# A change to a kernel

A Trainium2 kernel in Tile. Each change is traced through the code before it is run; then its result is given, and at the end why.

## The inputs

From the reference program:

~~~python
D_MODEL = 1024
BATCH = 1
SEQ = 1024
DEPTH = 1
D_RNN = D_MODEL
RNN_HEADS = 8
RNN_BLOCK = D_RNN // RNN_HEADS
RNN_CONV = 4
RG_C = 8.0
ATT_HEADS = 8
HEAD_DIM = 128
ATT_WIDTH = ATT_HEADS * HEAD_DIM
Q_BLOCK = 128
D_FF = 3 * D_MODEL
FFN_CONV = 3
EPS = 1e-6
IN_SPLITS = (D_RNN, D_RNN, ATT_WIDTH, ATT_WIDTH, ATT_WIDTH, D_MODEL, D_MODEL)
D_IN = sum(IN_SPLITS)
kernel_name = "hybrid_rglru_stickbreak_adaln_convffn"
_drawn_inputs = setup_inputs
def setup_inputs(seed: int = 0) -> dict:
    key = jax.random.key(seed)
    ks = jax.random.split(key, 24)
    n = jax.random.normal
    L, D = DEPTH, D_MODEL
    u = jax.random.uniform(ks[10], (L, D_RNN), minval=0.9, maxval=0.999)
    a0 = u ** (1.0 / RG_C)
    lam = jnp.log(a0) - jnp.log1p(-a0)
    return {
        "x": n(ks[0], (BATCH, SEQ, D), jnp.float32),
        "c": n(ks[1], (BATCH, D), jnp.float32),
        "ada_w": n(ks[2], (L, D, 6 * D), jnp.float32) * (0.5 * D ** -0.5),
        "ada_b": n(ks[3], (L, 6 * D), jnp.float32) * 0.01,
        "norm1_g": 1.0 + 0.05 * n(ks[4], (L, D), jnp.float32),
        "w_in": n(ks[5], (L, D, D_IN), jnp.float32) * D ** -0.5,
        "conv_w": n(ks[6], (L, RNN_CONV, D_RNN), jnp.float32) * RNN_CONV ** -0.5,
        "conv_b": n(ks[7], (L, D_RNN), jnp.float32) * 0.01,
        "rg_wa": n(ks[8], (L, RNN_HEADS, RNN_BLOCK, RNN_BLOCK), jnp.float32) * RNN_BLOCK ** -0.5,
        "rg_ba": n(ks[9], (L, D_RNN), jnp.float32) * 0.01,
        "rg_wx": n(ks[11], (L, RNN_HEADS, RNN_BLOCK, RNN_BLOCK), jnp.float32) * RNN_BLOCK ** -0.5,
        "rg_bx": n(ks[12], (L, D_RNN), jnp.float32) * 0.01,
        "rg_lambda": lam.astype(jnp.float32),
        "q_norm_g": 1.0 + 0.05 * n(ks[13], (L, HEAD_DIM), jnp.float32),
        "k_norm_g": 1.0 + 0.05 * n(ks[14], (L, HEAD_DIM), jnp.float32),
        "w_out": n(ks[15], (L, D, D), jnp.float32) * D ** -0.5,
        "norm2_g": 1.0 + 0.05 * n(ks[16], (L, D), jnp.float32),
        "ffn_up": n(ks[17], (L, D, 2 * D_FF), jnp.float32) * D ** -0.5,
        "ffn_conv_w": n(ks[18], (L, FFN_CONV, 2 * D_FF), jnp.float32) * FFN_CONV ** -0.5,
        "ffn_conv_b": n(ks[19], (L, 2 * D_FF), jnp.float32) * 0.01,
        "ffn_down": n(ks[20], (L, D_FF, D), jnp.float32) * D_FF ** -0.5,
    }
def setup_inputs(seed=0):
    import zlib
    import numpy as np
    out = dict(_drawn_inputs(seed))
    spreads = {}
    factors = {'ada_b': 2.856,
     'conv_b': 5.451,
     'rg_ba': 64.0,
     'rg_bx': 25.317,
     'q_norm_g': 8.0,
     'k_norm_g': 8.0,
     'ffn_conv_b': 8.0}
    for name, (base, spread) in spreads.items():
        noise = np.random.default_rng([zlib.crc32(name.encode()), seed]).standard_normal(out[name].shape)
        drawn = base * np.exp(spread * noise) if base else spread * noise
        out[name] = __import__('jax').numpy.asarray(drawn.astype(out[name].dtype))
    for name, factor in factors.items():
        out[name] = (out[name] * factor).astype(out[name].dtype)
    return out
~~~

## The kernel

This version passes the check below. Parts that the changes do not touch are left out, as marked.

~~~python
import math
from contextlib import ExitStack
import concourse.bass as bass
import concourse.tile as tile
from concourse import mybir
from concourse._compat import with_exitstack
from concourse.masks import make_identity
F32 = mybir.dt.float32
F32R = mybir.dt.float32r
I32 = mybir.dt.int32
BF16 = mybir.dt.bfloat16
AF = mybir.ActivationFunctionType
ALU = mybir.AluOpType
P = 128
S = 1024
D = 1024
NB = D // P
H2 = 512
HEADS = 8
DFF = 3072
NF = DFF // P
GRP = 6
EPS = 1e-6
RG_C = 8.0
COLS = [("g1", 8), ("cb", 8), ("ba", 8), ("bx", 8), ("lam", 8), ("g2", 8), ("gq", 1), ("gk", 1), ("cw", 32),
        ("ab", 48), ("fb", 48), ("fw", 144)]
BUFS = {"raw": 2, "wh": 4, "wl": 4, "pre": 4, "beta": 3, "sg": 4}
WHOLE = (5, 7)
AHEAD = 2000
@with_exitstack
def trunk(ctx, tc, x, x_t, c, cols, ada_t, w_in, rg_w, w_out, ffn_up, ffn_down, out):
# ... lines 32 to 38 left out
    cst = ctx.enter_context(tc.tile_pool(name="cst", bufs=1))
    A = ctx.enter_context(tc.tile_pool(name="A", bufs=32))
    B = ctx.enter_context(tc.tile_pool(name="B", bufs=8))
    W = ctx.enter_context(tc.tile_pool(name="W", bufs=2))
    def atile(name):
        return A.tile([P, H2], F32R, tag="a", name=name)
    def btile(name):
        return B.tile([P, S], F32, tag="b", name=name)
    def lo_of(out_, full, hi_):
        return tt(out=out_, in0=full, in1=hi_.bitcast(F32), op=ALU.subtract)
    ident = cst.tile([P, P], F32, name="ident")
    make_identity(nc, ident)
    sel = W.tile([P, 4, P], F32, tag="raw", name="sel").rearrange("p k m -> p (k m)")[:, :256].rearrange("p (a b) -> p a b", a=16)
# ... lines 52 to 54 left out
    selr = cst.tile([P, 16, 16], F32R, name="selr")
    nc.vector.tensor_copy(selr, sel)
    par = cst.tile([P, sum(k for _, k in COLS)], F32, name="par")
    nc.sync.dma_start(par, cols)
    mod = cst.tile([P, 48], F32, name="mod")
# ... lines 60 to 63 left out
    def col(name, j=0, k=1):
        return par[:, first[name] + j:first[name] + j + k]
    one = ExitStack()
    pp = one.enter_context(tc.tile_pool(name="m1p", bufs=1, space=bass.MemoryType.PSUM))
    cb = one.enter_context(tc.tile_pool(name="cb", bufs=1)).tile([P, D], F32, name="cb")
    gqs = cst.tile([P, 1], F32, name="gqs")
    def rsqrt(pool, src, p, n, scale, name):
        m = pool.tile([P, n], F32, tag="rs_m", name=name + "m", bufs=1)[:p]
        y = pool.tile([P, n], I32, tag="rs_y", name=name + "y", bufs=1)[:p]
        r = pool.tile([P, n], F32, tag="rs_r", name=name + "r", bufs=1)[:p]
        t = pool.tile([P, n], F32, tag="rs_t", name=name + "t", bufs=1)[:p]
# ... lines 75 to 78 left out
        for _ in range(3):
# ... lines 80 to 86 left out
    s1 = cst.tile([P, NB], F32, name="s1")
    s2 = cst.tile([P, NB], F32, name="s2")
    sp8 = cst.tile([P, NB], F32, name="sp8")
    nsp8 = cst.tile([P, NB], F32, name="nsp8")
    m1 = one.enter_context(tc.tile_pool(name="m1", bufs=1))
    def wsplit(w, j, n, name, ahead=AHEAD, lo_eng=None):
        kk = 4 // n
        parts = []
        with tc.high_priority(offset=ahead):
            for i in range(NB // kk):
                raw = W.tile([P, kk, n * P], F32, tag="raw", name=f"{name}r{i}", bufs=2)
                for b in range(n):
                    nc.sync.dma_start(raw[:, :, b * P:(b + 1) * P], w[j + b, :, kk * i:kk * i + kk, :])
                wh = W.tile([P, kk, n * P], F32R, tag="wh", name=f"{name}h{i}", bufs=4)
                wl = W.tile([P, kk, n * P], F32R, tag="wl", name=f"{name}l{i}", bufs=4)
                nc.scalar.copy(wh, raw)
                (lo_eng or nc.vector).tensor_tensor(out=wl, in0=raw, in1=wh.bitcast(F32), op=ALU.subtract)
                parts.append((wh, wl))
        return parts
    def dot(t, n):
        stt(out=t, in0=t, scalar=1.0, in1=cb, op0=ALU.mult, op1=ALU.mult, accum_out=mod[:, n:n + 1])
    def modulate(t, n):
        dot(t, n)
        tt(out=mod[:, n:n + 1], in0=mod[:, n:n + 1], in1=col("ab", n), op=ALU.add)
    def halves(t, hf):
        return t[:, hf * H2:(hf + 1) * H2]
    def gemm(acc, parts, hi, lo, hfs, ks=range(NB)):
        for k in ks:
            wh, wl = parts[k // 4]
            for i, (w, r) in enumerate(((wh, hi), (wh, lo), (wl, hi))):
                for hf in hfs:
                    mm(acc[hf], w[:, k % 4], r[k][hf], start=(k == 0 and i == 0), stop=(k == NB - 1 and i == 2))
    ab1 = cst.tile([P, NB], F32, name="ab1")
    nc.vector.tensor_scalar_add(ab1, col("ab", 8, 8), 1.0)
    ada_rows = ada_t.rearrange("(n p) k -> n p k", p=P)
    def load_modulation(j):
        if j == 0:
            both = m1.tile([P, 2, D], F32, tag="vh", name="ada0")
# ... lines 125 to 127 left out
        elif j % 3 < 2:
            both = m1.tile([P, 2, D], F32, tag=("vh", "vl")[j % 3], name=f"ada{j}")
            nc.sync.dma_start(both, ada_t.rearrange("(n p) k -> p n k", p=P)[:, j:j + 9:8, :])
            sh, sc = both[:, 0], both[:, 1]
        else:
            sh = m1.tile([P, D], F32, tag="ah", name=f"ada{j}", bufs=2)
            sc = m1.tile([P, D], F32, tag="al", name=f"ada{8 + j}", bufs=2)
# ... lines 135 to 137 left out
    def scale_shift(j, sc, sh):
        if j:
            dot(sc, 8 + j)
        dot(sh, j)
        stt(out=s1[:, j:j + 1], in0=mod[:, 8 + j:9 + j], scalar=ab1[:, j:j + 1], in1=col("g1", j),
            op0=ALU.add, op1=ALU.mult)
        return tt(out=mod[:, j:j + 1], in0=mod[:, j:j + 1], in1=col("ab", j), op=ALU.add)
    def first_split(comp, rtag, htag, ltag, eng):
        parts = []
        for i in range(2):
            raw = (W if rtag == "raw" else m1).tile([P, 4, P], F32, tag=rtag, name=f"w{comp}_0r{i}", bufs=BUFS[rtag])
            nc.sync.dma_start(raw, w_in[comp * NB, :, 4 * i:4 * i + 4, :])
            wh = (W if htag == "wh" else m1).tile([P, 4, P], F32R, tag=htag, name=f"w{comp}_0h{i}", bufs=BUFS[htag])
            wl = (W if ltag == "wl" else m1).tile([P, 4, P], F32R, tag=ltag, name=f"w{comp}_0l{i}", bufs=BUFS[ltag])
            nc.scalar.copy(wh, raw)
            eng.tensor_tensor(out=wl, in0=raw, in1=wh.bitcast(F32), op=ALU.subtract)
            parts.append((wh, wl))
        return parts
    R2 = 32 + NB
    tmp = m1.tile([P, H2], F32, tag="prr", name="sel2f", bufs=4)[:, :NB * R2].rearrange("p (a b) -> p a b", a=NB)
# ... lines 158 to 161 left out
    sel2 = m1.tile([P, H2], F32R, tag="prr", name="sel2", bufs=4)[:, :NB * R2].rearrange("p (a b) -> p a b", a=NB)
    nc.vector.tensor_copy(sel2, tmp)
    er = m1.tile([P, NB, P], F32R, tag="ada", name="er")[:R2]
# ... lines 165 to 167 left out
    eps = cst.tile([P, 1], F32, name="eps")
# ... lines 169 to 173 left out
    ada0 = load_modulation(0)
    first_w = {3: first_split(3, "raw", "wh", "wl", nc.gpsimd)}
    first_w[2] = first_split(2, "pre", "wh", "wl", nc.gpsimd)
    ada1 = load_modulation(1)
    first_w[6] = first_split(6, "pre", "beta", "sg", nc.gpsimd)
    st = pp.tile([P, H2], F32, tag="st", name="stx")[:R2, :P]
    with tc.high_priority(offset=AHEAD):
        for j in range(NB):
            sq = m1.tile([P, S], F32, tag="y", name=f"sq{j}", bufs=2)
# ... lines 183 to 186 left out
            else:
                sh = m1.tile([P, S], F32R, tag="ah", name=f"sh{j}", bufs=2)
                sl_ = m1.tile([P, S], F32R, tag="al", name=f"sl{j}", bufs=2)
# ... lines 190 to 196 left out
                terms = [(sel2, sh), (sel2, sl_)]
            for n, (sel_, s_) in enumerate(terms):
                for t in range(NB):
                    mm(st, sel_[:, t], s_[:, t * P:(t + 1) * P], start=(j + t + n == 0),
                       stop=(j == NB - 1 and t == NB - 1 and n == len(terms) - 1))
        dot(ada0[0], 8)
        def small(tag, dt=F32):
            return m1.tile([P, P], dt, tag=tag, name=f"x{tag}")[:R2]
# ... lines 205 to 215 left out
        rbs = m1.tile([P, S], F32, tag="y", name="rbs", bufs=2)
        rb = [pp.tile([P, H2], F32, tag=tag, name=f"rb{tag}") for tag in ("st", "py")]
# ... lines 218 to 223 left out
    first_acc = {comp: [pp.tile([P, H2], F32, tag=tag, name=f"acc{comp}_0_{hf}", bufs=2) for hf in range(2)]
# ... lines 225 to 246 left out
    tu = cst.tile([P, NB], F32, name="tu")
    ts_ = cst.tile([P, NB], F32, name="ts_")
    tz = cst.tile([P, NB], F32, name="tz")
# ... lines 250 to 266 left out
    dram = ctx.enter_context(tc.tile_pool(name="dr", bufs=1, space=bass.MemoryType.DRAM))
    ybd = dram.tile([HEADS, P, S], F32, name="ybd")
    gts = dram.tile([2, D], F32, name="gts")
    rkd = dram.tile([HEADS, S], F32, name="rkd")
    x2d = dram.tile([NB, P, D], F32, name="x2d")
    h2d = dram.tile([NB, P, H2], F32, name="h2d")
    yed = dram.tile([NF, P, S], F32, name="yed")
    td = dram.tile([NF, P, S], F32, name="td")
    def proj(comp, h, evac):
        parts = wsplit(w_in, comp * NB + h, 1, f"w{comp}_{h}") if h or comp not in first_acc else None
        for hf in range(2):
            if parts:
                acc = pp.tile([P, H2], F32, tag="acc", name=f"acc{comp}_{h}_{hf}", bufs=2)
                gemm({hf: acc}, parts, hi, lo, (hf,))
            else:
                acc = first_acc[comp][hf]
            with tc.high_priority(offset=AHEAD):
                evac(hf, acc)
    def pre(name):
        return m1.tile([P, H2], F32, tag="pre", name=name, bufs=4)
    def prr(name):
        return m1.tile([P, H2], F32R, tag="prr", name=name, bufs=4)
    def squares(st, base, hf, acc, nm):
        sh, sq, sl_ = prr(f"sh{nm}"), pre(f"sq{nm}"), prr(f"sl{nm}")
        act(sh, acc, AF.Square)
        act(sq, acc, AF.Square)
        lo_of(sl_, sq, sh)
        for s_ in (sh, sl_):
            for t in range(4):
                row = base + 4 * hf + t
                mm(st, selr[:, row], s_[:, t * P:(t + 1) * P], start=(row == 0 and s_ is sh),
                   stop=(row == 15 and s_ is sl_))
    def qk(h):
        st = pp.tile([P, H2], F32, tag="st", name=f"st{h}", bufs=1)[:16, :P]
        kg = [None, None]
        def evac_k(hf, acc):
            kg[hf] = pre(f"kg{h}_{hf}")
            act(kg[hf], acc, AF.Identity, scale=col("gk"))
            squares(st, 0, hf, acc, f"k{h}_{hf}")
        qh = B.tile([P, S], F32R, tag="b", name=f"qh{h}")
        ql = B.tile([P, S], F32R, tag="b", name=f"ql{h}")
        def evac_q(hf, acc):
            act(halves(qh, hf), acc, AF.Identity, scale=gqs)
            stt(out=halves(ql, hf), in0=acc, scalar=gqs, in1=halves(qh, hf).bitcast(F32),
                op0=ALU.mult, op1=ALU.subtract)
            squares(st, 8, hf, acc, f"q{h}_{hf}")
        proj(3, h, evac_k)
        proj(2, h, evac_q)
        with tc.high_priority(offset=AHEAD):
            r16 = rsqrt(m1, st, 16, P, 1.0 / P, f"r{h}")
            ptr = pp.tile([P, H2], F32, tag="st", name=f"rt{h}", bufs=1)[:, :16]
            nc.tensor.transpose(ptr, r16, ident[:16, :16])
            rkq = m1.tile([P, 24], F32, tag="rkq", name=f"rkq{h}", bufs=2)
# ... lines 320 to 322 left out
            kh = B.tile([P, S], F32R, tag="b", name=f"kh{h}")
            kl = B.tile([P, S], F32R, tag="b", name=f"kl{h}")
            for hf in range(2):
                rb = m1.tile([P, H2], F32, tag="prr", name=f"rb{h}_{hf}", bufs=4)
# ... lines 327 to 331 left out
    def values(h):
        parts = wsplit(w_in, 4 * NB + h, 2, f"wv{h}")
        vh = m1.tile([P, NB, 2 * P], F32R, tag="vh", name=f"vh{h}")
        vl = m1.tile([P, NB, 2 * P], F32R, tag="vl", name=f"vl{h}")
        for tq in range(4):
            hf = tq // 2
            acc = pp.tile([P, H2], F32, tag="acc", name=f"accv{h}_{tq}", bufs=2)
            for k in range(NB):
                wh, wl = parts[k // 2]
                for t in range(2):
                    ts_ = slice((tq % 2 * 2 + t) * P, (tq % 2 * 2 + t + 1) * P)
                    for i, (r, w) in enumerate(((hi, wh), (hi, wl), (lo, wh))):
                        mm(acc[:, t * 2 * P:(t + 1) * 2 * P], r[k][hf][:, ts_], w[:, k % 2],
                           start=(k == 0 and i == 0 and t == 0),
# ... lines 346 to 352 left out
    def attention(h, y, qh, ql, kh, kl, rkq, vt):
        vh, vl = vt
        d0 = (h % 2) * P
        for g in range(NB // 2):
            nslab = (2 * g + 5) // 4
            ah = [m1.tile([P, 4, 2, P], F32R, tag="ah", name=f"ah{h}_{g}_{i}", bufs=2) for i in range(nslab)]
            al = [m1.tile([P, 4, 2, P], F32R, tag="al", name=f"al{h}_{g}_{i}", bufs=2) for i in range(nslab)]
            for e in range(2):
# ... lines 361 to 364 left out
                for i in range((qb + 4) // 4 - 1, -1, -1):
# ... lines 366 to 368 left out
                    z = pp.tile([P, H2], F32, tag="z", name=f"z{h}_{qb}_{i}", bufs=2)
# ... lines 370 to 372 left out
                    beta = m1.tile([P, H2], F32, tag="beta", name=f"beta{h}_{qb}_{i}", bufs=3)
                    st = m1.tile([P, H2 + 1], F32, tag="st", name=f"stk{h}_{qb}_{i}", bufs=3)
# ... lines 375 to 391 left out
                    tp = pp.tile([P, H2], F32, tag="tp", name=f"tp{h}_{qb}_{i}", bufs=2)
# ... lines 393 to 397 left out
            ada = m1.tile([P, D], F32, tag="ada", name=f"ada{h}_{g}")
# ... lines 399 to 401 left out
            py = pp.tile([P, H2], F32, tag="py", name=f"py{h}_{g}", bufs=1)
            nkb = 2 * g + 2
            for kb in range(nkb):
                e0 = 1 if kb == 2 * g + 1 else 0
                for i, (vv, aa) in enumerate(((vh, ah), (vh, al), (vl, ah))):
                    mm(py[:, e0 * P:2 * P], vv[:, kb, d0:d0 + P], aa[kb // 4][:, kb % 4, e0:2],
                       start=(kb == 0 and i == 0), stop=(kb == nkb - 1 and i == 2))
            nc.scalar.copy(y[:, 2 * g * P:(2 * g + 2) * P], py[:, :2 * P])
    def gate_b(h):
        sg = []
        def evac_g(hf, acc):
            g = m1.tile([P, H2], F32, tag="sg", name=f"sg{h}_{hf}", bufs=4)
            act(g, acc, AF.Sigmoid)
            sg.append(g)
        proj(6, h, evac_g)
        return sg
    def gate_row(i):
        n = (16, 40)[i]
        ptr = pp.tile([P, H2], F32, tag="st", name=f"gt{i}p", bufs=1)[:NB, :P]
        nc.tensor.transpose(ptr, mod[:, n:n + 8], ident)
        row = m1.tile([P, P], F32, tag="rs_m", name=f"gt{i}r")[:NB]
        nc.vector.tensor_copy(row, ptr)
        nc.sync.dma_start(gts[i].rearrange("(t p) -> t p", p=P), row)
    for h in range(HEADS):
        y = m1.tile([P, S], F32, tag="y", name=f"yb{h}", bufs=2)
# ... lines 427 to 446 left out
    fps = banks.enter_context(tc.tile_pool(name="fps", bufs=2, space=bass.MemoryType.PSUM))
    def acc_tile(name):
        return fps.tile([P, S], F32, tag="acc", name=name, bufs=3)
    m3 = ctx.enter_context(tc.tile_pool(name="m3", bufs=2, side="right"))
    wo = [[None, None] for _ in range(NB)]
    with ExitStack() as both:
        wo1 = both.enter_context(tc.tile_pool(name="wo1", bufs=1))
        def wo_rows(k, tags=None):
            h_, l_ = [], []
            for hf in range(2):
                raw = W.tile([P, H2], F32, tag="raw", name=f"wor{k}_{hf}", bufs=2)
                nc.sync.dma_start(raw, w_out[k * P:(k + 1) * P, hf * H2:(hf + 1) * H2])
                for lst, nm in ((h_, "h"), (l_, "l")):
                    if tags:
                        tag, n = tags[len(h_) + len(l_)]
                        lst.append(m2.tile([P, H2], F32R, tag=tag, name=f"wo{nm}{k}_{hf}", bufs=n))
                    else:
                        lst.append(wo1.tile([P, H2], F32R, tag=f"wo{nm}{k}_{hf}", name=f"wo{nm}{k}_{hf}"))
                nc.scalar.copy(h_[hf], raw)
                lo_of(l_[hf], raw, h_[hf])
            wo[k] = (h_, l_)
        m2 = both.enter_context(tc.tile_pool(name="m2", bufs=2))
        def proj2(comp, h):
            parts = wsplit(w_in, comp * NB + h, 1, f"w{comp}_{h}")
            acc = acc_tile(f"acc{comp}_{h}")
            gemm([halves(acc, 0), halves(acc, 1)], parts, hi, lo, (0, 1))
            return acc
        def t2(tag, h, hf, dt=F32, bufs=2):
            return m2.tile([P, H2], dt, tag=tag, name=f"{tag}{h}_{hf}", bufs=bufs)
        order = [None]
        def act_next(*args, **kw):
            with tc.issue_after(order[0]) if order[0] is not None else ExitStack():
                order[0] = act(*args, **kw).ins
        def lru_head(h):
            acc = proj2(0, h)
            raw = m2.tile([P, 2, P], F32, tag="rg", name=f"rg{h}")
            nc.sync.dma_start(raw, rg_w[h])
            gh = m2.tile([P, 2, P], F32R, tag="rgh", name=f"rgh{h}")
            gl = m2.tile([P, 2, P], F32R, tag="rgl", name=f"rgl{h}")
            nc.scalar.copy(gh, raw)
            lo_of(gl, raw, gh)
            xcs = []
            with tc.high_priority(offset=AHEAD):
                for hf in range(2):
                    o = hf * H2
                    xc = t2("xc", h, hf)
                    act(xc, acc[:, o:o + H2], AF.Identity, bias=col("cb", h), scale=col("cw", 3 * NB + h))
                    for d in (1, 2, 3):
                        i0 = max(0, d - o)
                        stt(out=xc[:, i0:], in0=acc[:, o + i0 - d:o + H2 - d], scalar=col("cw", (3 - d) * NB + h),
                            in1=xc[:, i0:], op0=ALU.mult, op1=ALU.add)
                    xcs.append(xc)
            rs, is_ = [], []
            for hf in range(2):
                xh, xl = t2("xh", h, hf, F32R, 1), t2("xl", h, hf, F32R, 1)
                nc.gpsimd.tensor_scalar(out=xh, in0=xcs[hf], scalar1=1.0, scalar2=None, op0=ALU.mult)
                lo_of(xl, xcs[hf], xh)
                for i, (b, nm, lst) in enumerate((("ba", "r", rs), ("bx", "i", is_))):
                    pg = fps.tile([P, H2], F32, tag="px", name=f"pg{h}_{hf}_{b}", bufs=2)
                    mm(pg, gh[:, i], xh, start=True, stop=False)
                    mm(pg, gh[:, i], xl, start=False, stop=False)
                    mm(pg, gl[:, i], xh, start=False, stop=True)
                    dst = t2(nm, h, hf)
                    act_next(dst, pg, AF.Sigmoid, bias=col(b, h))
                    lst.append(dst)
            ths = []
            for hf in range(2):
                th = t2("th", h, hf)
                act_next(th, rs[hf], AF.Tanh, scale=sp8[:, h:h + 1])
                tt(out=is_[hf], in0=is_[hf], in1=xcs[hf], op=ALU.mult)
                ths.append(th)
            return rs, is_, ths
        def lru_tail(h, rs, is_, ths):
            as_, hs = [], []
            for hf in range(2):
                a, th = t2("aa", h, hf), ths[hf]
                act_next(a, rs[hf], AF.Exp, scale=nsp8[:, h:h + 1])
                act(rs[hf], a, AF.Square)
                stt(out=th, in0=rs[hf], scalar=1.0, in1=th, op0=ALU.add, op1=ALU.mult)
                as_.append(a)
            for hf in range(2):
                act_next(ths[hf], ths[hf], AF.Sqrt)
                tt(out=is_[hf], in0=is_[hf], in1=ths[hf], op=ALU.mult)
                y = t2("hs", h, hf)
                nc.vector.tensor_tensor_scan(out=y, data0=as_[hf], data1=is_[hf],
                                             initial=0.0 if hf == 0 else hs[0][:, H2 - 1:H2],
                                             op0=ALU.mult, op1=ALU.add)
                hs.append(y)
            return hs
        def gate(comp, h, func):
            acc = proj2(comp, h)
            gs = []
            for hf in range(2):
                gs.append(t2(f"gate{comp}", h, hf))
                with tc.high_priority(offset=AHEAD):
                    act_next(gs[hf], halves(acc, hf), func)
            return gs
        gt1 = wo1.tile([P, D], F32, name="gt1", bufs=1)
        nc.sync.dma_start(gt1, gts[0:1].broadcast_to((P, D)))
        for h in range(HEADS):
            mix.append(btile(f"mix{h}"))
            nc.sync.dma_start(mix[h], ybd[h])
            head = lru_head(h)
            gelu = gate(1, h, AF.Gelu_apprx_tanh)
            hs = lru_tail(h, *head)
            ga = gate(5, h, AF.Sigmoid) if h >= len(early_ga) else [halves(early_ga[h], hf) for hf in range(2)]
            for g in (gelu, ga):
                for hf in range(2):
                    tt(out=hs[hf], in0=hs[hf], in1=g[hf], op=ALU.mult)
            for hf in range(2):
                tt(out=halves(mix[h], hf), in0=halves(mix[h], hf), in1=hs[hf], op=ALU.add)
            if 2 <= h < 6:
                wo_rows(h - 2)
        mh = [[None, None] for _ in range(NB)]
        ml = [[None, None] for _ in range(NB)]
        for hf in range(2):
            for k in range(NB):
                mh[k][hf] = atile(f"mh{k}_{hf}")
                ml[k][hf] = atile(f"ml{k}_{hf}")
                nc.scalar.copy(mh[k][hf], halves(mix[k], hf))
                lo_of(ml[k][hf], halves(mix[k], hf), mh[k][hf])
                if hf == 0 and k < 4:
                    wo_rows(4 + k, [(("xh", 1), ("xl", 1), ("xc", 2), ("xc", 2)), (("r", 2), ("r", 2), ("th", 2), ("th", 2)),
                                    (("i", 2), ("i", 2), ("aa", 2), ("aa", 2)),
                                    (("gate1", 2), ("gate1", 2), ("gate5", 2), ("gate5", 2))][k])
        x2 = []
        def out_block(t):
            hf, ts_ = t // 4, slice((t % 4) * P, (t % 4 + 1) * P)
            xt = btile(f"x2_{t}")
            nc.sync.dma_start(xt, x[t * P:(t + 1) * P, :])
            acc = acc_tile(f"ao{t}")
            for k in range(NB):
                wh, wl = wo[k]
                for i, (m, w) in enumerate(((mh, wh), (mh, wl), (ml, wh))):
                    for nf in range(2):
                        mm(halves(acc, nf), m[k][hf][:, ts_], w[nf],
                           start=(k == 0 and i == 0), stop=(k == NB - 1 and i == 2))
            for nf in range(2):
                og = m2.tile([P, H2], F32, tag="hs", name=f"og{t}_{nf}")
                tt(out=og, in0=halves(acc, nf), in1=halves(gt1, nf), op=ALU.mult)
                tt(out=halves(xt, nf), in0=og, in1=halves(xt, nf), op=ALU.add)
            x2.append(xt)
            nc.sync.dma_start(x2d[t], xt)
            junk = m2.tile([P, D], BF16, tag="hs", name=f"junk2_{t}")
            ss = m3.tile([P, 1], F32, tag="ss", name=f"ss2_{t}")
            act(junk, xt, AF.Square, accum_out=ss)
            r2 = rsqrt(m3, ss, P, 1, 1.0 / D, f"r2_{t}")
            act(xt, xt, AF.Identity, scale=r2)
        def normed(hf, j, dsts):
            px = fps.tile([P, H2], F32, tag="px", name=f"px2{hf}_{j}", bufs=2)
            for u in range(4):
                nc.tensor.transpose(px[:, u * P:(u + 1) * P], x2[4 * hf + u][:, j * P:(j + 1) * P], ident)
            for dst in dsts:
                act(dst, px, AF.Identity, bias=mod[:, 24 + j:25 + j], scale=s2[:, j:j + 1])
        Bm = {n: ([None] * 4, [None] * 4) for n in range(1, 8)}
        for t in range(4):
            out_block(t)
        for n, j0 in ((1, 0), (2, 4)):
            for i in range(4):
                h_, l_ = atile(f"b{n}h{i}"), atile(f"b{n}l{i}")
                hn = m3.tile([P, H2], F32, tag="hn", name=f"hn0_{j0 + i}", bufs=3)
                normed(0, j0 + i, (hn, h_))
                lo_of(l_, hn, h_)
                nc.sync.dma_start(h2d[j0 + i], hn)
                Bm[n][0][i], Bm[n][1][i] = h_, l_
        def in_turn(tag, name, dt, n_w, n_f, count={}):
            n = count[tag] = count.get(tag, -1) + 1
            if n % (n_w + n_f) < n_w:
                return W.tile([P, H2], dt, tag=tag, name=name, bufs=n_w)
            return F.tile([P, H2], dt, tag=tag, name=name, bufs=n_f)
        def part_tiles(f, n):
            if n == 5:
                return [F.tile([P, H2], F32R, tag=f"x1{a}", name=f"u{a}{f}_5", bufs=2) for a in "hl"]
            return [in_turn(f"w{a}", f"u{a}{f}_{n}", F32R, 4, 1) for a in "hl"]
        def split(full, h_, l_):
            nc.scalar.copy(h_, full)
            lo_of(l_, full, h_)
        EARLY = 6
        ups, ys, cs, raw, banks_of = {}, {}, {}, {}, {}
        def piece(f, row, half):
            return ffn_up[f + NF * row, :, 4 * half:4 * half + 4, :]
        def blk(t):
            return t.rearrange("p (k m) -> p k m", k=4)
        def parts_of(f, n, key):
            h_, l_ = part_tiles(f, n)
            split(raw[f, key], h_, l_)
            ups[f, n] = h_, l_
        def early_weights(f, n):
            t = raw[f, n] = W.tile([P, H2], F32, tag="raw", name=f"e{n}_{f}", bufs=2)
            nc.sync.dma_start(blk(t), piece(f, 0, n - 1))
            parts_of(f, n, n)
        for f in range(2):
            for n in (1, 2):
                early_weights(f, n)
        for t in range(4, NB):
            out_block(t)
    banks.close()
    H = ctx.enter_context(tc.tile_pool(name="H", bufs=24, reuse_waits="tile"))
    F = ctx.enter_context(tc.tile_pool(name="F", bufs=1, reuse_waits="tile"))
    fps = banks.enter_context(tc.tile_pool(name="ups", bufs=2, space=bass.MemoryType.PSUM, reuse_waits="tile"))
    def bank_tile(name):
        return fps.tile([P, H2], F32, tag="q", name=name, bufs=6)
    def htile(name, dt=F32R):
        return H.tile([P, H2], dt, tag="h", name=name)
    RAWS = {"R": 3, "Q": 2, "a": 1, "d": 2}
    def load(f, key, row, half):
        raw[f, key] = F.tile([P, H2], F32, tag=f"raw{key}", name=f"{key}{f}", bufs=RAWS[key])
        nc.sync.dma_start(blk(raw[f, key]), piece(f, row, half))
    def add(f, key, row, half):
        nc.gpsimd.dma_start(blk(raw[f, key]), piece(f, row, half), accum_op=ALU.add)
    def x1(f):
        parts_of(f, 5, "R")
        add(f, "R", 0, 0)
    def x2_(f):
        parts_of(f, 6, "R")
        add(f, "R", 0, 1)
    def x3(f):
        parts_of(f, 7, "Q")
    def x4(f):
        parts_of(f, 3, "R")
    def a11(f):
        parts_of(f, 1, "Q")
        add(f, "Q", 1, 0)
    def a12(f):
        parts_of(f, 2, "a")
    def a22(f):
        parts_of(f, 4, "d")
    def load_r(f):
        load(f, "R", 1, 0)
        add(f, "R", 1, 1)
    def load_q(f):
        load(f, "Q", 0, 0)
        if f < EARLY:
            add(f, "Q", 1, 0)
    def load_a(f):
        if f >= EARLY:
            load(f, "a", 0, 1)
    def load_d(f):
        load(f, "d", 1, 1)
    def product(bank, f, n, first, last):
        w = ups.pop((f, n))
        for k in range(4):
            ks = slice(k * P, (k + 1) * P)
            for i, (a, b) in enumerate(((0, 0), (0, 1), (1, 0))):
                mm(bank, w[a][:, ks], Bm[n][b][k], start=(first and k == 0 and i == 0),
                   stop=(last and k == 3 and i == 2), skip_group_check=True)
    def early(f, n):
        if n == 1:
            banks_of[f] = bank_tile(f"e1_{f}"), F.tile([P, S], F32, tag="es", name=f"es{f}", bufs=3)
            product(banks_of[f][0], f, 1, True, True)
            nc.scalar.copy(halves(banks_of[f][1], 1), banks_of[f][0])
        else:
            es, bank = banks_of.pop(f)[1], bank_tile(f"e2_{f}")
            product(bank, f, 2, True, True)
            tt(out=halves(es, 0), in0=bank, in1=halves(es, 1), op=ALU.add)
            nc.sync.dma_start(yed[f], es)
    def conv_steps(f):
        if f < 0:
            return [[]] * 5
        def taps(i, d):
            j, y = ((f, ys[f][0]), (NF + f, ys[f][1]))[i]
            if d == 0:
                cs[f, i] = btile(f"c{j}")
                act(cs[f, i], y, AF.Identity, bias=col("fb", j), scale=col("fw", 2 * 48 + j))
            else:
                stt(out=cs[f, i][:, d:], in0=y[:, :S - d], scalar=col("fw", (2 - d) * 48 + j), in1=cs[f, i][:, d:],
                    op0=ALU.mult, op1=ALU.add)
        def gate():
            act(cs[f, 0], cs[f, 0], AF.Gelu_apprx_tanh)
        def finish():
            tt(out=cs[f, 0], in0=cs[f, 0], in1=cs[f, 1], op=ALU.mult)
            nc.sync.dma_start(td[f], cs[f, 0])
        return [[lambda: taps(0, 0), lambda: taps(0, 1)], [lambda: taps(0, 2), lambda: taps(1, 0)],
                [lambda: taps(1, 1)], [gate, lambda: taps(1, 2)], [finish]]
    def begin(f):
        if f >= NF:
            return
        bx = bank_tile(f"bx{f}")
        if f < EARLY:
            yg = btile(f"yg{f}")
            nc.sync.dma_start(yg, yed[f])
            product(bx, f, 6, True, False)
            yv = F.tile([P, S], F32, tag="es", name=f"yv{f}", bufs=3)
            tt(out=halves(yv, 0), in0=bx, in1=halves(yg, 1), op=ALU.add)
        else:
            yg, yv = btile(f"yg{f}"), None
            product(bx, f, 1, True, False)
            nc.scalar.copy(halves(yg, 1), bx)
        begun[f] = bx, yg, yv
    def up(f, extra={}):
        is_early = f < EARLY
        bx, yg, yv = begun.pop(f)
        if yv is None:
            yv = btile(f"yv{f}")
        ys[f] = yg, yv
        p1, u, v = halves(yg, 1), halves(yv, 0), halves(yv, 1)
        by = bank_tile(f"by{f}")
        conv_ = conv_steps(f - 1)
        if not is_early:
            order = (7, 6, 2, 5, 0, 3, 4)
            todo = {1: [(a12, f)], 2: [(load_q, f + 2)], 3: [(a11, f + 1)], 4: [(x4, f), (x1, f + 1)],
                    5: [(a22, f), (load_r, f + 3), (load_a, f + 1)], 6: [(x3, f + 1), (load_d, f + 1)], 7: [(x2_, f + 1)]}
            conv_ = dict(enumerate(conv_, 1))
        else:
            order = (7, 5, 0, 3, 4)
            if f + 1 < EARLY:
                todo = {1: [(x2_, f + 1)], 2: [(x4, f)], 3: [(a22, f)] + [(x1, f + 2)] * (f + 2 < EARLY), 4: [], 5: [(x3, f + 1)]}
            else:
                todo = {1: [(a11, f + 1)], 2: [(x4, f), (x1, f + 1)], 3: [(a22, f)], 4: [(x3, f + 1)], 5: [(x2_, f + 1)]}
            todo[2] = todo[2] + [(load_q, f + 2)]
            todo[3] = todo[3] + [(load_r, f + 3), (load_a, f + 1)]
            todo[4] = todo[4] + [(load_d, f + 1)]
            conv_ = dict(enumerate(conv_, 1))
        def total(dst, bank):
            if is_early:
                tt(out=dst, in0=bank, in1=p1, op=ALU.add)
            else:
                nc.scalar.copy(dst, bank)
        for slot, n in enumerate(order, 1):
            if n == 7:
                product(by, f, 7, True, False)
            elif n == 6:
                product(bx, f, 6, False, False)
            elif n == 2:
                bz = bank_tile(f"bz{f}")
                product(bz, f, 2, True, True)
            elif n == 5:
                product(bx, f, 5, False, False)
            elif n == 0:
                begin(f + 1)
            elif n == 3:
                product(bx, f, 3, False, True)
            elif n == 4:
                product(by, f, 4, False, True)
            for do, g in todo.get(slot, ()):
                if g < NF:
                    do(g)
            if n == 6:
                total(u, bx)
            elif n == 2:
                tt(out=halves(yg, 0), in0=bz, in1=p1, op=ALU.add)
            elif n == 5:
                total(v, bx)
                tt(out=v, in0=by, in1=v, op=ALU.subtract)
            elif n == 3:
                total(p1, bx)
            elif n == 4:
                tt(out=u, in0=by, in1=u, op=ALU.subtract)
            for do in conv_.get(slot, ()):
                do()
            for do in extra.get(slot, ()):
                do()
    begun = {}
    b11, b12, b22 = ([htile(f"n{n}_{i}", F32) for i in range(4)] for n in (11, 12, 22))
    b21 = [F.tile([P, H2], F32, tag="raw", name=f"n21_{i}", bufs=4) for i in range(4)]
    def keep(n, i, full, tile_):
        Bm[n][0][i], Bm[n][1][i] = tile_(f"b{n}h{i}"), tile_(f"b{n}l{i}")
        split(full, Bm[n][0][i], Bm[n][1][i])
    with tc.high_priority(offset=AHEAD):
        for i in range(4):
            nc.sync.dma_start(b11[i], h2d[i])
            nc.sync.dma_start(b21[i], h2d[4 + i])
        for f in range(3):
            load_r(f)
    t3 = [None] * 4
    def second_half(i):
        normed(1, i, (b12[i],))
        normed(1, 4 + i, (b22[i],))
        t3[i] = m3.tile([P, H2], F32, tag="hn", name=f"t3_{i}", bufs=3)
        tt(out=t3[i], in0=b12[i], in1=b22[i], op=ALU.subtract)
        tt(out=b12[i], in0=b11[i], in1=b12[i], op=ALU.subtract)
        tt(out=b11[i], in0=t3[i], in1=b11[i], op=ALU.subtract)
        nc.gpsimd.dma_start(b21[i], b11[i], accum_op=ALU.add)
    def early_part(q):
        if q < 2 * EARLY:
            early_weights(q // 2, q % 2 + 1)
    plan = {3: [lambda: keep(7, 0, t3[0], htile)], 4: [lambda: keep(7, 1, t3[1], htile)],
            5: [lambda: keep(7, 2, t3[2], htile), lambda: x1(0)],
            6: [lambda: keep(7, 3, t3[3], htile), lambda: keep(6, 0, b11[0], atile), lambda: keep(6, 1, b11[1], atile)],
            7: [lambda: keep(6, 2, b11[2], atile), lambda: keep(6, 3, b11[3], atile), lambda: keep(5, 0, b12[0], atile)],
            8: [lambda: keep(5, 1, b12[1], atile), lambda: x2_(0), lambda: load_q(0)],
            9: [lambda: keep(5, 2, b12[2], atile), lambda: keep(5, 3, b12[3], atile), lambda: load_d(0), lambda: x1(1)],
            10: [lambda: keep(3, 0, b22[0], htile), lambda: keep(3, 1, b22[1], htile), lambda: x3(0), lambda: load_q(1)],
            11: [lambda: keep(3, 2, b22[2], htile), lambda: keep(3, 3, b22[3], htile), lambda: keep(4, 0, b21[0], htile),
                 lambda: keep(4, 1, b21[1], htile)],
            12: [lambda: keep(4, 2, b21[2], htile), lambda: keep(4, 3, b21[3], htile)]}
    with tc.manual_schedule():
        for s_ in range(2 * EARLY + 1):
            if s_ < 2 * EARLY:
                early(s_ // 2, s_ % 2 + 1)
                early_part(s_ + 4)
            else:
                begin(0)
            if 2 <= s_ < 6:
                second_half(s_ - 2)
            for do in plan.get(s_, ()):
                do()
        for f in range(NF - 1):
            up(f)
        dparts, draws = {}, {}
        gt2 = F.tile([P, D], F32, tag="es", name="gt2", bufs=3)
        nc.sync.dma_start(gt2, gts[1:2].broadcast_to((P, D)))
        def down_load(f, part):
            t = in_turn("raw", f"dn{f}_{part}", F32, 2, 4)
            hf = part % 2
            if part < 2:
                nc.sync.dma_start(t, td[f][:, hf * H2:(hf + 1) * H2])
            else:
                nc.sync.dma_start(t, ffn_down[f * P:(f + 1) * P, hf * H2:(hf + 1) * H2])
                nc.gpsimd.tensor_tensor(out=t, in0=t, in1=halves(gt2, hf), op=ALU.mult)
            draws[f, part] = t
        def down_part(f, part):
            place = f % 7
            tile_ = htile if place in (1, 5, 6) else atile
            dparts[f, part] = tile_(f"d{part}h{f}"), tile_(f"d{part}l{f}")
            split(draws.pop((f, part)), *dparts[f, part])
        todo = [(f, part) for f in range(NF) for part in (0, 2, 3, 1)]
        at = [0, 0]
        def prepare(n, upto):
            for _ in range(n):
                if at[1] == len(todo) or todo[at[1]][0] >= upto:
                    return
                while at[0] < min(at[1] + 6, len(todo)):
                    down_load(*todo[at[0]])
                    at[0] += 1
                down_part(*todo[at[1]])
                at[1] += 1
        up(NF - 1, {1: [lambda: prepare(2, 1)], 2: [lambda: prepare(2, 1)], 3: [lambda: prepare(1, 2)],
                    4: [lambda: prepare(1, 2)], 5: [lambda: prepare(2, 2)], 6: [lambda: prepare(4, 3)],
                    7: [lambda: prepare(4, 4)]})
        banks.close()
        fps = ctx.enter_context(tc.tile_pool(name="dps", bufs=4, space=bass.MemoryType.PSUM, reuse_waits="tile"))
        last_conv = conv_steps(NF - 1)
        def load_x2(ts_of):
            for t in ts_of:
                x2[t] = btile(f"x3_{t}")
                nc.sync.dma_start(x2[t], x2d[t])
        def block_of(acc, t, f, nfs, first, last):
            hf, ts_ = t // 4, slice((t % 4) * P, (t % 4 + 1) * P)
            for i, (a, w) in enumerate(((0, 0), (0, 1), (1, 0))):
                for nf in nfs:
                    mm(halves(acc, nf), dparts[f, hf][a][:, ts_], dparts[f, 2 + nf][w], start=(first and i == 0),
                       stop=(last and i == 2))
        for g0 in range(0, NF, GRP):
            final = g0 + GRP == NF
            for hf in range(2):
                ts_of = range(4 * hf, 4 * hf + 4)
                accs = {t: fps.tile([P, S], F32, tag="d", name=f"ad{t}_{g0}", bufs=4) for t in ts_of}
                def close(t, cs_, acc):
                    tt(out=x2[t][:, cs_], in0=acc[:, cs_], in1=x2[t][:, cs_], op=ALU.add)
                    if final:
                        nc.sync.dma_start(out[t * P:(t + 1) * P, cs_], x2[t][:, cs_])
                if final and hf:
                    for t in ts_of:
                        for nfs in ((0, 1),) if t < NB - 2 else ((0,), (1,)):
                            for i in range(GRP):
                                block_of(accs[t], t, g0 + i, nfs, i == 0, i == GRP - 1)
                            close(t, slice(nfs[0] * H2, (nfs[-1] + 1) * H2), accs[t])
                else:
                    for i in range(GRP):
                        if g0 == 0 and hf and i == 0:
                            load_x2(ts_of)
                        for t in ts_of:
                            block_of(accs[t], t, g0 + i, (0, 1), i == 0, i == GRP - 1)
                            if i == GRP - 1:
                                close(t, slice(0, S), accs[t])
                        if g0 + hf == 0:
                            prepare(4, GRP + 1)
                            for do in last_conv[i - 1] if i else ():
                                do()
                            if i == 4:
                                load_x2(ts_of)
                        elif hf == 1:
                            prepare(4, g0 + GRP + 2 + i)
                        elif i == 0:
                            prepare(4, g0 + GRP + 1)
def lay_out(inputs):
    import numpy as np
    def blocks(w):
        return w.reshape(NB, P, -1, P).transpose(2, 1, 0, 3)
    i = {name: np.asarray(a) for name, a in inputs.items()}
    names = {"g1": "norm1_g", "cb": "conv_b", "ba": "rg_ba", "bx": "rg_bx", "lam": "rg_lambda", "g2": "norm2_g",
             "gq": "q_norm_g", "gk": "k_norm_g", "cw": "conv_w", "ab": "ada_b", "fb": "ffn_conv_b", "fw": "ffn_conv_w"}
    x = i["x"][0]
    laid = {
        "x": x,
        "x_t": x.T,
        "c": i["c"],
        "cols": np.concatenate([i[names[n]].reshape(k, P) for n, k in COLS]).T,
        "ada_t": i["ada_w"][0].T,
        "w_in": blocks(i["w_in"][0]),
        "rg_w": np.stack([i["rg_wa"][0], i["rg_wx"][0]], axis=2),
        "w_out": i["w_out"][0],
        "ffn_up": blocks(i["ffn_up"][0]),
        "ffn_down": i["ffn_down"][0],
    }
    return {name: np.ascontiguousarray(a) for name, a in laid.items()}
def kernel(**inputs):
    import concourse.bacc as bacc
    from concourse.bass_utils import run_bass_kernel_spmd
    nc = bacc.Bacc("TRN2", target_bir_lowering=False, num_devices=1, dynamic_dma_scratch_size=2048)
    arrays, args = {}, []
    for name, a in lay_out(inputs).items():
        arrays[f"in_{name}_dram"] = a
        args.append(nc.dram_tensor(f"in_{name}_dram", a.shape, mybir.dt.from_np(a.dtype), kind="ExternalInput").ap())
    args.append(nc.dram_tensor("out_0_dram", (1, S, D), F32, kind="ExternalOutput").ap())
    with tile.TileContext(nc, schedule_with_timeline_sim=True) as tc:
        trunk(tc, *args)
    r = run_bass_kernel_spmd(nc, [arrays], core_ids=[0])
    return r.results[0]["out_0_dram"]
~~~

## The check

Each version is built for the chip and then run in the instruction-level simulator with its race detector on. The run must end, and the outputs must be finite and agree with the reference within bounds. A version can fail by a data race, a semaphore race, a deadlock, NaN or inf, wrong values, a read of memory that it has not written, or a refusal by the build. The simulator fills memory that was never written with NaN and refuses most reads of bytes that still belong to an earlier tile. Tile gives a tile its slot at its first write; tiles of one tag take their slots in the order in which the code first writes them, while other ready work may be reordered; a deadlock over slots is found when the kernel is built. The race detector takes semaphore waits and drains, with what follows from them, as order. Queue order serves between TensorE's matmuls and transposes, except in the row-tile case below; on another engine it does not order a compute instruction's write after an earlier compute instruction's read, whatever the distance. It also counts as data races, when nothing orders them, two engines on one PSUM bank and 32-partition quadrant, reads included; two matmuls from different row tiles of one tiling mode into one bank and quadrant; and two Pool instructions in which different Q7 cores both read or both write the same 16 partitions, the cores being counted from each operand's start partition. A wait on an engine's compute instruction covers its earlier compute instructions. Most reads of SBUF or PSUM bytes last written under another tensor's name are refused, padding included.

## Change 1, to the kernel above

~~~diff
--- before.py
+++ after.py
@@ -631,13 +631,15 @@
             h_, l_ = part_tiles(f, n)
             split(raw[f, key], h_, l_)
             ups[f, n] = h_, l_
-        def early_weights(f, n):
-            t = raw[f, n] = W.tile([P, H2], F32, tag="raw", name=f"e{n}_{f}", bufs=2)
+        def early_load(f, n, t):
+            raw[f, n] = t
             nc.sync.dma_start(blk(t), piece(f, 0, n - 1))
-            parts_of(f, n, n)
+        def w_raw(name):
+            return W.tile([P, H2], F32, tag="raw", name=name, bufs=2)
         for f in range(2):
             for n in (1, 2):
-                early_weights(f, n)
+                early_load(f, n, w_raw(f"e{n}_{f}"))
+                parts_of(f, n, n)
         for t in range(4, NB):
             out_block(t)
     banks.close()
@@ -803,9 +805,15 @@
         Bm[n][0][i], Bm[n][1][i] = tile_(f"b{n}h{i}"), tile_(f"b{n}l{i}")
         split(full, Bm[n][0][i], Bm[n][1][i])
     with tc.high_priority(offset=AHEAD):
-        for i in range(4):
-            nc.sync.dma_start(b11[i], h2d[i])
-            nc.sync.dma_start(b21[i], h2d[4 + i])
+        for q, key in enumerate(("Q", "Q", "a", "d", "d"), 4):
+            early_load(q // 2, q % 2 + 1, F.tile([P, H2], F32, tag=f"raw{key}", name=f"e{q}", bufs=RAWS[key]))
+            if q % 2:
+                i = (q - 5) * 2
+                for j in (i, i + 1)[:4 - i]:
+                    nc.sync.dma_start(b11[j], h2d[j])
+                    nc.sync.dma_start(b21[j], h2d[4 + j])
+        for q in (9, 10):
+            early_load(q // 2, q % 2 + 1, w_raw(f"e{q}"))
         for f in range(3):
             load_r(f)
     t3 = [None] * 4
@@ -819,7 +827,10 @@
         nc.gpsimd.dma_start(b21[i], b11[i], accum_op=ALU.add)
     def early_part(q):
         if q < 2 * EARLY:
-            early_weights(q // 2, q % 2 + 1)
+            f, n = q // 2, q % 2 + 1
+            parts_of(f, n, n)
+            if q == 6:
+                early_load(5, 2, F.tile([P, H2], F32, tag="rawa", name="e11", bufs=RAWS["a"]))
     plan = {3: [lambda: keep(7, 0, t3[0], htile)], 4: [lambda: keep(7, 1, t3[1], htile)],
             5: [lambda: keep(7, 2, t3[2], htile), lambda: x1(0)],
             6: [lambda: keep(7, 3, t3[3], htile), lambda: keep(6, 0, b11[0], atile), lambda: keep(6, 1, b11[1], atile)],
~~~

### Trace

1. The hunks.
- Hunk 1: `early_weights` becomes `early_load(f, n, t)` (DMA only, sets `raw[f, n]`) plus `w_raw`. The loop for f = 0, 1 calls load, then `parts_of`, on W tag "raw", bufs 2.
- Hunk 2: the loop of `b11`/`b21` loads is replaced. Pieces q = 4..8 are prefetched into F tags rawQ, rawQ, rawa, rawd, rawd. The `h2d` loads are interleaved at odd q. Pieces q = 9, 10 go to W "raw".
- Hunk 3: `early_part` only splits. At q = 6 it loads piece (5, 2) into F tag rawa, named e11.

2. Hunk 1. The tile, the DMA and the split come in the same order as before, for e1_0, e2_0, e1_1, e2_1. `early_load` and `w_raw` close over W, `raw` and `piece`, which outlive the `both` block. The instruction stream here is unchanged.

3. Does every early piece get loaded? `enumerate(..., 4)` gives:
- q=4: (2,1) rawQ; q=5: (2,2) rawQ; q=6: (3,1) rawa; q=7: (3,2) rawd; q=8: (4,1) rawd.
- q=9: (4,2) W raw; q=10: (5,1) W raw; e11: (5,2) rawa.
`early_part(s_ + 4)` runs for s_ = 0..11 and acts for q = 4..11. It reads `raw[q // 2, q % 2 + 1]`. q=4 reads e4, q=8 reads e8, q=11 reads e11, which is loaded at s_ = 2 and read at s_ = 7. The source `piece(f, 0, n - 1)` is the same as before. Keys (f, 1) and (f, 2) do not collide with (f, "Q") and the other letter keys. All eight pieces are written under the name that is read.

4. Are all `b11`/`b21` tiles loaded? The odd q in the loop are 5 and 7.
- q=5: i = 0, `(0, 1)[:4]` gives j = 0, 1.
- q=7: i = (7 − 5)·2 = 4, `(4, 5)[:0]` is empty, so nothing is issued.
- q=9 belongs to the second loop, which holds no `h2d` load.
The new code loads `b11[0]`, `b11[1]`, `b21[0]`, `b21[1]`. The old `range(4)` also loaded indices 2 and 3. No other printed line reads `h2d`. The empty slice also keeps `b11[4]` from being indexed, so Python raises no IndexError.

5. Who first touches `b11[2]`? `second_half(s_ - 2)` runs for s_ = 2..5, so i = 2 comes at s_ = 4.
- `normed(1, 2, (b12[2],))` and `normed(1, 6, (b22[2],))` write b12 and b22, and `t3[2]` follows from them.
- `tt(out=b12[i], in0=b11[i], in1=b12[i], op=ALU.subtract)` reads `b11[2]`.
- The only remaining writer of `b11[2]` is the next line, `tt(out=b11[i], in0=t3[i], in1=b11[i], ...)`, which comes after that read and itself reads the tile.
So the first access to n11_2 is a read. The same holds for n11_3 at s_ = 5. For i = 0 and 1 the loads exist and these reads are sound.

6. `b21[2]` and `b21[3]`. Their first access is `nc.gpsimd.dma_start(b21[i], b11[i], accum_op=ALU.add)`. The Trainium skill's page "DMA: Bandwidth & Descriptors" states that an accumulating DMA reads its destination and writes it later. With no load, n21_2 is read as never-written memory or as an earlier tile's bytes. F opens after pools m2 and wo1 close, so stale bytes under another name are possible. `keep(4, 2, b21[2], htile)` at s_ = 12 consumes the result. This fault follows the one in step 5 by two lines.

7. How does the read in step 5 surface? H is opened after `banks.close()` and after m1, m2 and wo1 are released, so its 24 slots of 2 KiB probably lie on used bytes. The check refuses most reads of bytes last written under another tensor's name, and counts a read of unwritten memory as its own failure. Tile gives a slot at the first write, and here a read precedes the first write. What the builder does with such a tile, the Trainium skill does not say, so a refusal at build remains possible. If the read were let through on fresh memory, NaN would pass through `keep(5, 2, ...)` and `keep(6, 2, ...)` into the products.

8. Do the prefetched tiles deadlock on F slots?
- rawQ, 2 slots: e4 and e5 hold both. They are split at s_ = 0 and 1. `load_q(0)` comes at s_ = 8 and `load_q(1)` at s_ = 10, both after release.
- rawa, 1 slot: e6 is split at s_ = 2 by `parts_of(f, n, n)`, and only then is e11 loaded. e11 is split at s_ = 7. `load_a` first acts at f = 6, inside `up(5)`.
- rawd, 2 slots: e7 is split at s_ = 3, e8 at s_ = 4. `load_d(0)` comes at s_ = 9.
No F tag holds more live tiles than its bufs, and each `bufs=RAWS[key]` matches the tag's other users.

9. W "raw", 2 slots. The previous holders are e1_1 and e2_1. Their splits need wh/wl slots: `in_turn` counts 0..3 go to W's four wh and four wl slots, which wait only on earlier projections. e9 and e10 therefore get slots without waiting on any later work. They are split at s_ = 5 and 6. The next W "raw" users are the `down_load` tiles, far later. The sync queue is not blocked by anything behind these loads.

10. The order of `part_tiles` calls. `parts_of` still runs once per `early_part` for q = 4..11 at the same point, so the `in_turn` count and the W/F alternation are as before. `ups.pop((f, n))` finds (2,1) at s_ = 4, set at s_ = 0, and (5,2) at s_ = 11, set at s_ = 7.

11. Operands and space. Each new DMA is an fp32 copy from DRAM to a [128, 4, 128] SBUF view on the sync queue, without cast or accumulate. The tags rawQ, rawa and rawd already have size [P, H2] fp32 and the same bufs, so SBUF does not grow. PSUM is untouched. Tile derives the waits for e4..e11 from DMA write to `nc.scalar.copy` and `lo_of` reads; the only waits removed belong to the four dropped loads.

12. Weighing. The weight prefetch is complete and free of slot cycles. The index `i = (q - 5) * 2` drops the loads of `b11[2]`, `b11[3]`, `b21[2]`, `b21[3]` on every schedule. The first fault met should be the VectorE read of n11_2 in `second_half(2)`, then the accumulate into n21_2, then the same for i = 3. The forecast is a read of unwritten or foreign memory. A build refusal of the read-before-write tile, or a NaN report, ranks below it.

Verdict before the run: it reads memory that it has not written, or goes out of bounds (chance of passing: 2 in 100).

### Result

The version read memory that it had not written, or went out of bounds.

~~~text
RuntimeError: Attempt to read data for sbuf tensor n11_2_9546 (id: 1369) accessed memory that's potentially conflicting with
  - woh3_0_8128 (line 464, id: 1114)
~~~

## Trying a fix

Step 4 of the trace found this fault. The message's n11_2 is `b11[2]`, whose load `i = (q - 5) * 2` drops at q = 7; woh3_0 is a `wo1` tile from `wo_rows(3)` whose bytes still lie there. Using `i = q - 5` loads all four pairs.

~~~diff
--- before.py
+++ after.py
@@ -809,5 +809,5 @@
             early_load(q // 2, q % 2 + 1, F.tile([P, H2], F32, tag=f"raw{key}", name=f"e{q}", bufs=RAWS[key]))
             if q % 2:
-                i = (q - 5) * 2
+                i = q - 5
                 for j in (i, i + 1)[:4 - i]:
                     nc.sync.dma_start(b11[j], h2d[j])
~~~

With `i = q - 5`, q = 5 loads indices 0 and 1, and q = 7 loads 2 and 3; the slice `[:4 - i]` keeps both each time. Every `b11` and `b21` tile is then written before `second_half` reads it, in index order as before. No tile or byte is added. The remaining risk is a fault in the prefetch that the first one hid, such as an order over the `W` or `F` slots; steps 8 and 9 of the trace make that unlikely. Chance of passing: 90 in 100.

The patched version passed the check.

The run confirms that the four dropped loads were the fault and that the repaired prefetch passes in the simulator; the patched version was not run on a chip. The patch cures the fault: all eight `h2d` loads are back before their readers. It keeps the rest of the change. The slice `[:4 - i]` now cuts nothing off and could go; no other printed place needs mending.

## Why change 1 failed

The rule comes from the check: most reads of SBUF or PSUM bytes last written under another tensor's name are refused. In the passing kernel the loads over `range(4)` protected `second_half`, since each tile of both lists was written from `h2d` before its first read or accumulate.

The code settles the harm on a chip (not run): stale bytes would replace `h2d[2]`, `h2d[3]`, `h2d[6]`, `h2d[7]` and reach the products through `keep(5, ...)`, `keep(6, ...)` and `keep(4, ...)`.

The trace in hindsight. Steps 4 and 5 decided it and hold. The result settles the doubts of step 7: the build accepted a tile read before its first write, and the slot lay on used bytes. Step 7 had only called that placement probable. The patched version keeps the prefetch and passed, which supports steps 8 to 10 in the simulator. The end of step 11 is false, though nothing turned on it: besides the waits of the four dropped loads, the loads for q = 4 to 8 and q = 11 lost their waits for a slot of `W`'s tag "raw", since they now go to tiles of `F`. In the failing run the faults on `b21[2]`, `b21[3]` and i = 3 were not reached.

To carry over. When a plain loop of loads is folded into another loop with computed indices and a slice, list the indices issued on every trip and compare the set with the old range. For each index that drops out, find the tile's first access; a read or an accumulating DMA there meets another tile's bytes or memory that was never written.
